# Two-layer modulated transformer: mixed attention, dense FFN, routed eight-expert layer

A Trainium2 kernel in Tile, and a series of changes to it. Each change is traced through the code, then its result is given.

Activations stay in SBUF in `X`, feature chunks by token columns, while weights stream in through `raw`, mostly on the sync queue. Most products run on TensorE with operands cut into a rounded high part and a remainder, written by ScalarE and VectorE and accumulated in PSUM. The second layer picks two experts per token; `rank` sorts the experts other than expert 0 by load, and `slots` gathers tokens with one-hot matmuls, runs seven hidden chunks per expert and scatters the gated results back into `X`. `experts` preloads nine weight tiles, then builds two alternative arms chosen by `long` and a third block for overflow. Dependencies between tiles and the release of pool slots order the engines.

## The inputs

The reference program's inputs, by name, type and shape:

~~~text
x: float32 [1, 256, 1024]
c: float32 [1, 1024]
ctx: float32 [1, 256, 1024]
c_ctx: float32 [1024]
w_ada: float32 [2, 1024, 6144]
b_ada: float32 [2, 6144]
g_norm1: float32 [2, 1024]
g_norm2: float32 [2, 1024]
w_in: float32 [2, 1024, 2816]
w_out: float32 [2, 1024, 1024]
attn_sink: float32 [2, 4]
ret_decay_logit: float32 [2, 2, 4]
ret_gn: float32 [2, 256]
diff_lambda: float32 [2, 4, 32]
diff_gn: float32 [2, 256]
conv_w: float32 [2, 4, 256]
conv_b: float32 [2, 256]
lru_wa: float32 [2, 2, 4, 64, 64]
lru_ba: float32 [2, 2, 256]
lru_wx: float32 [2, 2, 4, 64, 64]
lru_bx: float32 [2, 2, 256]
lru_lambda: float32 [2, 2, 256]
ffn_w1: float32 [1, 1024, 2816]
ffn_w3: float32 [1, 1024, 2816]
ffn_w2: float32 [1, 2816, 1024]
moe_router: float32 [1, 1024, 8]
moe_w1: float32 [1, 8, 1024, 3584]
moe_w3: float32 [1, 8, 1024, 3584]
moe_w2: float32 [1, 8, 3584, 1024]
final_norm: float32 [1024]
~~~

## The kernel

This version passes the check below. Parts that the changes do not touch are left out, as marked.

~~~python
import math
from contextlib import ExitStack, nullcontext
import numpy as np
import concourse.bass as bass
import concourse.tile as tile
from concourse import mybir
F32 = mybir.dt.float32
F32R = mybir.dt.float32r
I32 = mybir.dt.int32
U32 = mybir.dt.uint32
AF = mybir.ActivationFunctionType
ALU = mybir.AluOpType
AX = mybir.AxisListType
PSUM = bass.MemoryType.PSUM
P = 128
D = 1024
KT = D // P
NL = 256
NT = 512
HD = 64
WINDOW = 128
EPS = 1e-6
FF = 2816
NF = FF // P
HF = NF // 2
NE = 8
FE = 3584
NCH = FE // 512
CAPS = ((128,), (128, 64), (128,), (128,), (64,), (64,), (64,), (64,))
SHORT = ((64,), (128, 64), (128,), (64,), (64,), (64,), (64,), (64,))
ORDER = ((0, 7), (4, 3), (1, 1), (4, 4), (1, 1), (5, 4), (1, 1), (5, 3), (2, 7), (6, 1), (1, 1), (6, 4), (1, 1),
         (6, 2), (3, 7), (7, 2), (1, 1), (7, 3), (1, 1), (7, 2))
ORDER_SHORT = ((0, 3), (1, 1), (0, 3), (2, 1), (0, 1), (3, 2), (1, 1), (3, 3), (2, 1), (3, 2), (4, 1), (1, 1), (4, 3),
               (2, 1), (4, 3), (1, 1), (5, 3), (2, 1), (5, 3), (1, 1), (5, 1), (6, 2), (2, 1), (6, 3), (1, 1), (6, 2),
               (7, 1), (2, 1), (7, 3), (1, 1), (7, 1), (2, 1), (7, 2))
OVER = tuple(sum(c) for c in CAPS)
def paired(caps):
    return caps == (64,)
NEG = -1e30
GELU_C = math.sqrt(2.0 / math.pi)
_LC = {}
# ... lines 42 to 50 left out
NCST = _off
_TA = {n: i * P for i, n in enumerate(("ident", "ones", "half", "r64", "r32"))}
NTA = P * len(_TA)
_TR = {n: i * P for i, n in enumerate(("iota", "iota64", "fold"))}
NTR = P * len(_TR)
NTS = P + 32
_TM = {"ma": 0, "mb": P, "cosA": 256, "sinA": 512, "cosR": 768, "sinR": 1024, "cosD": 1280, "sinD": 1536}
NTM = 1792
TICKS = (((0,) * 8, 0, 1, 1), ((0,) * 8, 0, 1, 2))
class Net:
    def __init__(self, ctx, tc, I, out):
# ... lines 62 to 64 left out
        self.const = ctx.enter_context(tc.tile_pool(name="const", bufs=1))
        self.cst = self.const.tile([P, NCST], F32, name="cst")
        self.tab = self.const.tile([P, NTA], F32, name="tab")
        self.X = self.const.tile([P, KT, NT], F32, name="X")
        self.mod = [self.const.tile([P, 48, 2], F32, name=f"mod{l}") for l in range(2)]
        self.amp = [[self.const.tile([P, KT, 2], F32, name=f"amp{l}{i}") for i in range(2)] for l in range(2)]
        self.sc = self.const.tile([P, KT, 32], F32, name="sc")
        nc.sync.dma_start(self.cst, I["cst"])
        nc.sync.dma_start(self.tab, I["tab"])
        for h in range(2):
            nc.sync.dma_start(self.X[:, 4 * h:4 * h + 4], I["xT"][:, 4 * h:4 * h + 4])
        self.nr = [0, 0]
        self.bg = []
        self.extra = None
        self.wide = 0
        self.pre = {}
        self.ring = []
        self.ndq = 0
    def acopy(self, o, i):
        self.nc.scalar.activation(o, i, AF.Copy)
    def nm(self, s):
        self.uid += 1
        return f"{s}_{self.uid}"
    def c(self, name, l=0, i=None, n=1):
        o, w = _LC[l, name]
        return self.cst[:, o:o + w] if i is None else self.cst[:, o + i:o + i + n]
    def t(self, name, n=P):
        if name in _TR:
            return self.tabr[:, _TR[name]:_TR[name] + n]
        return self.tab[:, _TA[name]:_TA[name] + n]
    def stile(self, tag, dt, base, i):
        n = self.nr[i]
        self.nr[i] += 1
        more = self.extra[1 + i] if self.extra else 0
        own = n % (base + more) >= base
        pool, bufs, t = (self.extra[0], more, tag + "x") if own else (self.stream, base, tag)
        return pool, dict(tag=t, bufs=bufs)
    def dq(self):
        self.ndq += 1
        return self.nc.scalar if self.ndq <= 8 and self.ndq % 2 else self.nc.sync
    def raw(self, src, n=2048):
        if self.ring:
            t = self.ring[self.nr[0] % len(self.ring)]
            self.nr[0] += 1
        else:
            pool, kw = self.stile("raw", F32, 3, 0)
            t = pool.tile([P, 2048], F32, name=self.nm("raw"), **kw)
        self.dq().dma_start(t[:, :n], src)
        return t
    def wtile(self, name):
        pool, kw = self.stile("w", F32R, 3, 1)
        return pool.tile([P, 2048], F32R, name=self.nm(name), **kw)
    def split(self, t, n=2048, step=1024):
        if self.wide:
            hi, lo = self.wtile("whi"), self.wtile("wlo")
            for c in range(0, n, self.wide):
                c = slice(c, c + self.wide)
                self.nc.scalar.activation(hi[:, c], t[:, c], AF.Copy)
                self.nc.vector.tensor_sub(lo[:, c], t[:, c], hi[:, c].bitcast(F32))
# ... lines 124 to 133 left out
    def weights(self, src, n=2048, step=1024):
        return self.split(self.raw(src, n), n, step)
    def to_parts(self, hi, lo, src):
        self.nc.scalar.activation(hi, src, AF.Copy)
        return self.nc.vector.tensor_sub(lo, src, hi.bitcast(F32))
    def mm3(self, out, lhi, llo, rhi, rlo, first, last):
        mm = self.nc.tensor.matmul
        mm(out, llo, rhi, start=first, stop=False)
        mm(out, lhi, rlo, start=False, stop=False)
        mm(out, lhi, rhi, start=False, stop=last)
    def silu_c(self):
        nc = self.nc
        nc.vector.memset(self.sc, 0.0)
        cc = self.c("c")
        th = self.const.tile([P, 16], F32, name="thc")
        nc.scalar.activation(th, cc, AF.Tanh, scale=0.5)
        nc.vector.scalar_tensor_tensor(th, th, 1.0, cc, ALU.add, ALU.mult)
        nc.vector.tensor_scalar(self.sc[:, :, 0:2], th.rearrange("p (k s) -> p k s", s=2), 0.5, None, ALU.mult)
    def scratch(self, pool, bufs):
        return lambda name: pool.tile([P, 512], F32, tag="t", name=self.nm(name), bufs=bufs)
    def ada(self, l, g, scratch):
        nc = self.nc
        st = {}
        def step(k):
            if k == 0:
                st["ps"] = self.ps.tile([P, 512], F32, tag="ada", name=self.nm("ada"), bufs=1)
            w = self.raw(self.I["ada"][l, g, k])
            for j in range(4):
                nc.tensor.matmul(st["ps"][32 * j:32 * j + 32, :], self.sc[:, k, :], w[:, j * 512:(j + 1) * 512],
                                 start=k == 0, stop=k == KT - 1)
        def last():
            sb = scratch()("adas")
            nc.scalar.activation(sb, st["ps"], AF.Copy)
            pt = self.ps.tile([P, 512], F32, tag="tp", name=self.nm("adat"))
# ... lines 168 to 181 left out
    def ada_first(self, b, scratch):
        nc = self.nc
        ps = self.ps.tile([P, 512], F32, tag="ada", name=self.nm("ada"), bufs=1)
        for h in range(2):
            w = self.raw(self.I["ada0"][b, h])
            for j in range(4):
                nc.tensor.matmul(ps[32 * j:32 * j + 32, :], self.sc[:, 4 * h + j, :], w[:, j * 512:(j + 1) * 512],
# ... lines 189 to 191 left out
        pt = self.ps.tile([P, 512], F32, tag="tp", name=self.nm("adat"))
        for c in range(4):
            nc.tensor.transpose(pt[:, c * P:(c + 1) * P], sb[:, c * P:(c + 1) * P], self.t("ident"))
        r = self.const.tile([P, 4, 2], F32, tag="rs", name=self.nm("adar"), bufs=2)
# ... lines 196 to 203 left out
    def tick(self, n=1):
        for _ in range(n):
            if self.bg:
                self.bg.pop(0)()
    def mcol(self, l, i, k, s):
        return self.mod[l][:, i * 8 + k, s:s + 1]
    def squares(self, k, n, pool):
        nc = self.nc
        sq = pool("nsq" if k else "nacc")
        nc.scalar.activation(sq[:, :n], self.X[:, k, :n], AF.Square)
        if k:
            nc.vector.tensor_add(self.acc[:, :n], self.acc[:, :n], sq[:, :n])
        else:
            self.acc = sq
    def rstd(self, n, pool):
        return self.inv_rms(self.acc, n, 1.0 / D, 1, pool)
    def inv_rms(self, sq, n, scale, halves, pool):
# ... lines 221 to 224 left out
        pc = self.ps.tile([P, 512], F32, tag="tp", name=self.nm("nms"))
        for t in range(nt):
            nc.tensor.matmul(pc[:, t * halves:(t + 1) * halves], sq[:, t * P:(t + 1) * P], cols, start=True, stop=True)
        r = self.const.tile([P, 8], F32, tag="rs", name=self.nm("rs"), bufs=2)
        nc.scalar.activation(r[:, :nt * halves], pc[:, :nt * halves], AF.Sqrt, bias=self.c("eps"), scale=scale)
        nc.vector.reciprocal(r[:, :nt * halves], r[:, :nt * halves])
        pr = self.ps.tile([P, 512], F32, tag="tp", name=self.nm("nrb"))
# ... lines 232 to 241 left out
    def modulate(self, l, i, n, hhi, hlo, r, k, tmp):
        nc = self.nc
        y = tmp()
        for s in range(n // NL):
            c = slice(s * NL, (s + 1) * NL)
            a, b = self.amp[l][i][:, k, s:s + 1], self.mcol(l, 3 * i, k, s)
            nc.vector.scalar_tensor_tensor(y[:, c], self.X[:, k, c], a, r[:, c], ALU.mult, ALU.mult)
            nc.scalar.activation(hhi[:, k, c], y[:, c], AF.Identity, bias=b)
            nc.vector.scalar_tensor_tensor(hlo[:, k, c], y[:, c], b, hhi[:, k, c].bitcast(F32), ALU.add, ALU.subtract)
    def mixers(self, l, r=None):
# ... lines 252 to 254 left out
        with ExitStack() as cx:
            mp = cx.enter_context(tc.tile_pool(name=f"mix{l}", bufs=1))
            hhi = self.hp.tile([P, KT, NT], F32R, tag="hhi", name=f"hhi{l}")
            hlo = self.hp.tile([P, KT, NT], F32R, tag="hlo", name=f"hlo{l}")
            self.tm = mp.tile([P, NTM], F32, name=f"tm{l}")
            bd = mp.tile([P, 8, P], F32, name=f"bd{l}")
            self.mp = mp
            mk = {"o": lambda: mp.tile([P, KT, NT], F32, tag="o", name=self.nm("o")),
                  "V": lambda: mp.tile([P, 4, 640], F32, tag="V", name=self.nm("V"))}
# ... lines 264 to 301 left out
            def proj(w, i, n):
                hi, lo = w[i]
                ps = self.ps.tile([P, 512], F32, tag="mm", name=self.nm("pp"))
                for k in range(KT):
                    s = slice(k * P, (k + 1) * P)
                    self.mm3(ps[:, :n], hi[:, s], lo[:, s], hhi[:, k, :n], hlo[:, k, :n], k == 0, k == KT - 1)
                return ps
            def pair(j, n):
                w = self.weights(I["win"][l, j])
                self.tick(TICKS[l][0][j])
                return [proj(w, i, n) for i in range(2)]
# ... lines 313 to 328 left out
            ohi = self.hp.tile([P, KT, NT], F32R, tag="hhi", name=f"ohi{l}")
            olo = self.hp.tile([P, KT, NT], F32R, tag="hlo", name=f"olo{l}")
            for k in range(KT):
                self.to_parts(ohi[:, k, :nq], olo[:, k, :nq], o[:, k, :nq])
            for j in range(4):
                w = self.weights(I["wout"][l, j])
                for i in range(2):
                    m = 2 * j + i
                    hi, lo = w[i]
                    ps = self.ps.tile([P, 512], F32, tag="mm", name=self.nm("po"))
# ... lines 339 to 347 left out
    def vproj(self, l, ch, hhi, hlo):
        nc = self.nc
        mm = nc.tensor.matmul
        pv = [self.ps.tile([P, 512], F32, tag=t, name=self.nm("pv")) for t in ("mm", "mm", "sc", "sc")]
        for k0 in range(0, KT, 2):
            if k0 % 4 == 0:
                w = self.weights(self.I["winv"][l, ch, k0 // 4], 1280, 640)
            V = yield
# ... lines 356 to 366 left out
    def residual(self, l, i, m, ps, n):
        for s in range(n // NL):
            sl = slice(s * NL, (s + 1) * NL)
            self.nc.vector.scalar_tensor_tensor(self.X[:, m, sl], ps[:, sl], self.mcol(l, i, m, s),
                                                self.X[:, m, sl], ALU.mult, ALU.add)
    SLOTS = dict(qk=10, a=8, p=5, pt=3, n=3, hn=2)
    def T(self, name, tag="a"):
        return self.mp.tile([P, 520], F32, tag=tag, name=self.nm(name), bufs=self.SLOTS[tag])[:, :512]
    def S(self, name, n=1, bufs=4):
        return self.mp.tile([P, n], F32, tag=f"s{n}", name=self.nm(name), bufs=bufs)
    def softplus_neg(self, out, z, n):
        nc = self.nc
        w = self.mp.tile([P, 5, n], F32, tag="spn", name=self.nm("spn"), bufs=2)
# ... lines 380 to 394 left out
    def small(self, l):
        nc, mp = self.nc, self.mp
        r = {}
        sp2 = mp.tile([P, 2, 4], F32, name=f"sp2{l}")
# ... lines 399 to 402 left out
        hb = mp.tile([P, 8], F32, name=f"hb{l}")
# ... lines 404 to 406 left out
        lg = mp.tile([P, 4, 8], F32, name=f"lg{l}")
# ... lines 408 to 412 left out
        lam = mp.tile([P, 4], F32, name=f"lam{l}")
        dl2 = mp.tile([P, 2, 32], F32, name=f"dl2{l}")
# ... lines 415 to 422 left out
        gn = mp.tile([P, 4], F32, name=f"gn{l}")
# ... lines 424 to 427 left out
    def decay(self, h, lg, dist):
        nc = self.nc
        dpos, dneg, dl = dist
        W = []
# ... lines 432 to 444 left out
    def tmv(self, name):
        return self.tm[:, _TM[name]:_TM[name] + NL]
    def rope(self, ps, n, scale, kind, rot):
# ... lines 448 to 450 left out
        pr = self.ps.tile([P, 512], F32, tag="tp", name=self.nm("rot"))
# ... lines 452 to 457 left out
    def silu_in(self, ps, n):
        nc = self.nc
        g = self.T("sg", "qk")
        nc.scalar.activation(g[:, :n], ps[:, :n], AF.Tanh, scale=0.5)
        nc.vector.scalar_tensor_tensor(g[:, :n], g[:, :n], 1.0, ps[:, :n], ALU.add, ALU.mult)
        return g
    def gelu_in(self, ps, n):
        nc = self.nc
        y, z = self.T("gy"), self.T("gz", "n")
        nc.scalar.activation(y[:, :n], ps[:, :n], AF.Copy)
        nc.scalar.activation(z[:, :n], ps[:, :n], AF.Square)
        nc.vector.tensor_scalar(z[:, :n], z[:, :n], 0.044715, 1.0, ALU.mult, ALU.add)
        nc.vector.tensor_mul(z[:, :n], z[:, :n], y[:, :n])
        nc.scalar.activation(z[:, :n], z[:, :n], AF.Tanh, scale=GELU_C)
        nc.vector.scalar_tensor_tensor(y[:, :n], z[:, :n], 1.0, y[:, :n], ALU.add, ALU.mult)
        return y
    def lru_in(self, l, j, ps):
        nc = self.nc
        xp = self.mp.tile([P, 520], F32, tag="a", name=self.nm("xp"), bufs=self.SLOTS["a"])
# ... lines 477 to 487 left out
    def lru(self, l, j, u, gl, bd, cols, o, full):
# ... lines 489 to 491 left out
        for d in range(2):
            th = []
            for g in range(2):
                ps = self.ps.tile([P, 512], F32, tag="sc", name=self.nm("gate"))
# ... lines 496 to 523 left out
    def head_rstd(self, y, n):
        nc = self.nc
        sq = self.T("hq", "hn")
        nc.scalar.activation(sq[:, :n], y[:, :n], AF.Square)
        return self.inv_rms(sq, n, 1.0 / HD, 2, lambda name: self.T(name, "n"))
    def transpose_p(self, ps, nk):
        nc = self.nc
        out = []
        for i0 in range(0, nk, 2):
            pt = self.ps.tile([P, 512], F32, tag="tp", name=self.nm("ptp"))
# ... lines 534 to 540 left out
        return out
    def blocks(self, full):
        return [(0, 0, 4), (P, 0, 4)] + ([(2 * P, NL, 2), (3 * P, NL, 2)] if full else [])
    def pv(self, po, q0, k0, nk, pts, V, vcols):
        for i in range(nk):
            for hd, vcol in enumerate(vcols):
                c = (2 * (i % 2) + hd) * P
                self.nc.tensor.matmul(po[hd * HD:(hd + 1) * HD, q0:q0 + P], V[:, k0 // P + i, vcol:vcol + HD],
                                      pts[i // 2][:, c:c + P], start=i == 0, stop=i == nk - 1)
    def diff(self, l, q, k, V, cols, o, full):
        nc = self.nc
        n = NT if full else NL
        for j in range(2):
            po = self.ps.tile([P, 512], F32, tag="acc", name=self.nm("do"), bufs=1)
            for q0, k0, nk in self.blocks(full):
                w = nk * P
                pw = []
                for h in (2 * j, 2 * j + 1):
                    pm = []
                    mx = self.S("mx", 8, 6)
                    for m in range(2):
                        r = (h % 2) * HD + 32 * m
                        ps = self.ps.tile([P, 512], F32, tag="sc", name=self.nm("ds"))
# ... lines 564 to 583 left out
    def swa(self, l, q, k, V, cols, o, full):
# ... lines 585 to 587 left out
        for j in range(2):
            po = self.ps.tile([P, 512], F32, tag="acc", name=self.nm("ao"), bufs=1)
            r = j * HD
            for bi, (q0, k0, nk) in enumerate(self.blocks(full)):
                w = nk * P
                pw = []
                for h in (2 * j, 2 * j + 1):
                    ps = self.ps.tile([P, 512], F32, tag="sc", name=self.nm("as"))
# ... lines 596 to 614 left out
    def retention(self, l, q, k, g, V, cols, o, full):
# ... lines 616 to 622 left out
        for j in range(2):
            po = self.ps.tile([P, 512], F32, tag="acc", name=self.nm("ro"), bufs=1)
            for h in (2 * j, 2 * j + 1):
                r = (h % 2) * HD
                W = self.decay(h, cols["lg"], dist)
                self.tick(TICKS[l][2])
                for qs, keys in [(0, ((0, 0), (1, 0), (2, 1), (3, 1)))] + ([(NL, ((2, 0), (3, 0)))] if full else []):
                    for i, (kt, tb) in enumerate(keys):
                        if i % 2 == 0:
                            ps = self.ps.tile([P, 512], F32, tag="sc", name=self.nm("rs"))
# ... lines 633 to 646 left out
    def ffn(self, l):
        nc, I = self.nc, self.I
        with self.tc.tile_pool(name="ffn", bufs=1) as fp:
            hhi = self.hp.tile([P, KT, NT], F32R, tag="hhi", name="fhhi")
            hlo = self.hp.tile([P, KT, NT], F32R, tag="hlo", name="fhlo")
# ... lines 652 to 660 left out
            for hf in range(2):
                uhi = fp.tile([P, HF, NT], F32R, tag="uhi", name=f"uhi{hf}")
                ulo = fp.tile([P, HF, NT], F32R, tag="ulo", name=f"ulo{hf}")
                f = 0
                while f < HF:
                    nf = 2 if f == 0 else 1
                    w = [self.weights(I["ffn13"][hf * HF + f + i]) for i in range(nf)]
                    pss = [[self.ps.tile([P, 512], F32, tag=t, name=self.nm("pf")) for t in ("mm", "sc")] for _ in range(nf)]
# ... lines 669 to 675 left out
                    for i in range(nf):
                        u = fp.tile([P, NT], F32, tag="u", name=self.nm("u"), bufs=2)
# ... lines 678 to 682 left out
                for m in range(KT):
                    w = self.weights(I["ffn2"][hf, m], HF * P)
                    ps = self.ps.tile([P, 512], F32, tag=("mm", "sc")[m % 2], name=self.nm("pf2"))
# ... lines 686 to 694 left out
    def route_start(self, l):
        nc, rp = self.nc, self.rp
        st = self.rt = {}
        mk = st["mk"] = lambda name, shape, dt=F32: rp.tile(shape, dt, name=name)
# ... lines 699 to 703 left out
        def step(half):
# ... lines 705 to 708 left out
            pt = self.ps.tile([P, 512], F32, tag="ada", name=self.nm("sht"), bufs=1)
# ... lines 710 to 714 left out
            pb = self.ps.tile([P, 512], F32, tag="ada", name=self.nm("shr"), bufs=1)
# ... lines 716 to 723 left out
    def route_step(self, l, m):
        nc, st = self.nc, self.rt
        x = self.X[:, m, :NL]
        if m == 0:
            st["lg"] = [self.ps.tile([P, 512], F32, tag="tp", name=self.nm("lgt")) for _ in range(2)]
            st["zt"] = [self.ps.tile([P, 512], F32, tag=t, name=self.nm("zt"), bufs=n)
# ... lines 730 to 743 left out
    def route(self, l):
# ... lines 745 to 748 left out
        ps = self.ps.tile([P, 512], F32, tag="mm", name=self.nm("rss"))
# ... lines 750 to 754 left out
        M = mk("M", [P, 2, NE])
# ... lines 756 to 767 left out
        ps = self.ps.tile([P, 512], F32, tag="mm", name="cnt")
        MM = M.rearrange("p t e -> p (t e)")
# ... lines 770 to 772 left out
        nc.vector.tensor_scalar(pm, M, -4096.0, 4096.0, ALU.mult, ALU.add)
        self.rows(0, M[:, :, 0])
        nc.vector.tensor_add(pm, pm, ps[:, 0:16].rearrange("p (t e) -> p t e", t=2))
        nc.vector.tensor_add(pm[:, 1], pm[:, 1], ps[:, 16:24])
        tot = mk("tot", [P, 2, NE])
        nc.vector.tensor_copy(tot.rearrange("p t e -> p (t e)"), ps[:, 16:32])
        st["top"], st["fx"] = (mx, oh, w), fx
        st["lists"] = tot, pm, gate
        self.spos, self.sgate = ([[v[:, tt, 0:1]] for tt in T2] for v in (pm, gate))
    def rows(self, half, after):
        nc, st = self.nc, self.rt
        late = st["mk"](f"late{half}", [P, 2])
        nc.vector.scalar_tensor_tensor(late, after, 0.0, st["rs"], ALU.mult, ALU.add)
        for tt in range(2):
            xs = self.X[:, 4 * half:4 * half + 4, NL + tt * P:NL + (tt + 1) * P]
            zt = st["zt"][2 * tt + half].rearrange("p (k c) -> p k c", k=4)
            ins = nc.vector.scalar_tensor_tensor(xs, zt, late[:, tt:tt + 1], xs, ALU.mult, ALU.add)
        return ins
    def gates(self):
        nc, st = self.nc, self.rt
        T2 = range(2)
        mx, oh, w = st["top"]
        gate = st["lists"][2]
        for tt in T2:
            nc.vector.tensor_sub(w[tt][:, 0:1], mx[tt][:, 1:2], mx[tt][:, 0:1])
            nc.scalar.activation(w[tt][:, 1:2], w[tt][:, 0:1], AF.Exp)
            nc.vector.tensor_scalar(w[tt][:, 2:3], w[tt][:, 1:2], 1.0, None, ALU.add)
            nc.vector.reciprocal(w[tt][:, 2:3], w[tt][:, 2:3])
            nc.vector.tensor_mul(w[tt][:, 3:4], w[tt][:, 1:2], w[tt][:, 2:3])
            nc.vector.tensor_scalar(oh[tt][:, 0], st["tab"][:, P:P + 8], st["fx"][tt][:, 0:1], w[tt][:, 2:3],
                                    ALU.is_equal, ALU.mult)
            nc.vector.scalar_tensor_tensor(gate[:, tt], oh[tt][:, 1], w[tt][:, 3:4], oh[tt][:, 0], ALU.mult, ALU.add)
    def rank(self):
        nc, st = self.nc, self.rt
        mk, tab = st["mk"], st["tab"]
        io8, low = tab[:, P:P + 8], tab[:, P + 8:P + 16]
        over, short = tab[:, P + 16:P + 24], tab[:, P + 24:P + 32]
        tot, pm, gate = st["lists"]
        key, cmp, rank = mk("key", [P, NE]), mk("cmp", [P, NE, NE]), mk("rank", [P, NE])
        nc.vector.tensor_scalar(key, low, 1e-3, None, ALU.mult)
        ln = mk("len", [P, NE])
        nc.vector.tensor_add(ln, tot[:, 0], tot[:, 1])
        nc.vector.tensor_add(key, key, ln)
        kf = key.unsqueeze(1).to_broadcast([P, NE, NE])
        ke = key.unsqueeze(2).to_broadcast([P, NE, NE])
        nc.vector.tensor_tensor(cmp, kf, ke, ALU.is_gt)
        nc.vector.reduce_sum(rank, cmp, AX.X)
        perm = mk("perm", [P, NE, NE])
        nc.vector.tensor_tensor(perm, rank.unsqueeze(1).to_broadcast([P, NE, NE]),
                                io8.unsqueeze(2).to_broadcast([P, NE, NE]), ALU.is_equal)
        def by_slot(name, v):
            tmp = mk(name + "_t", [P, NE, NE])
            nc.vector.tensor_mul(tmp, perm, v.unsqueeze(1).to_broadcast([P, NE, NE]))
            r = mk(name, [P, NE])
            nc.vector.reduce_sum(r, tmp, AX.X)
            return r
        order = by_slot("order", io8)
        count = by_slot("count", ln)
        self.oi, self.ci = mk("oi", [P, NE], I32), mk("ci", [P, NE + 2], I32)
        nc.vector.tensor_copy(self.oi, order)
        more = mk("more", [P, NE + 2])
        for c, v in ((NE + 1, short), (NE, over)):
            nc.vector.tensor_sub(more[:, :NE], count, v)
            nc.vector.tensor_scalar(more[:, :NE], more[:, :NE], 0.0, None, ALU.max)
            nc.vector.reduce_sum(more[:, c:c + 1], more[:, :NE], AX.X)
        nc.vector.tensor_copy(self.ci, more)
        self.rows(1, self.rt["lists"][1][:, :, 0])
        self.gates()
        for n, v, at in (("sp", pm, self.spos), ("sg", gate, self.sgate)):
            for tt in range(2):
                r = by_slot(f"{n}{tt}", v[:, tt])
                at[tt] += [r[:, q:q + 1] for q in range(1, NE)]
    def places(self, s, base, width):
        nc, mo = self.nc, self.mo
        G = mo.tile([P, 2, P], F32, tag="G", name=self.nm("G"), bufs=2)
        sp = mo.tile([P, 4], F32, tag="spb" if s == 1 else "sp", name=self.nm("spb"),
                     bufs=2 if s == 1 else 3)
        for tt in range(2):
            at = self.spos[tt][s]
            if base:
                nc.vector.tensor_scalar(sp[:, tt:tt + 1], at, float(-base), None, ALU.add)
                at = sp[:, tt:tt + 1]
            nc.vector.tensor_scalar(G[:, tt], self.t("iota" if width == P else "iota64"), at, None, ALU.is_equal)
        return G, sp
    def gather(self, s, base, width, first=False, whole=False):
        nc, mo, aux = self.nc, self.mo, self.aux
        big = "b" if s == 1 else ""
        G, sp = self.places(s, base, width)
        GT = mo.tile([P, NL], F32R, tag="GT" + big, name=self.nm("GT"), bufs=2 if big else 3)
        if whole:
            xs = [mo.tile([P, KT, 64], F32, tag="xn", name=self.nm("xn"), bufs=2)]
        else:
            xs = [mo.tile([P, KT, P], F32R, tag=f"x{i}{big}{width if big else ''}", name=self.nm("xg"),
                          bufs=1 if big else 2) for i in range(2 if width == P else 1)]
        nk = 512 // width
        for part in range(KT // nk):
            pool, tag = (self.hpp, "h") if part and first else (aux, "x")
            px = pool.tile([P, 512], F32, tag=tag, name=self.nm("px"))
            for k in range(nk):
                kk = part * nk + k
                for tt in range(2):
                    nc.tensor.matmul(px[:, k * width:(k + 1) * width], self.X[:, kk, NL + tt * P:NL + (tt + 1) * P],
                                     G[:, tt, :width], start=tt == 0, stop=tt == 1)
            v = px.rearrange("p (k c) -> p k c", k=nk)
            sl = slice(part * nk, (part + 1) * nk)
            if whole:
                self.acopy(xs[0][:, sl], v)
            elif width == P:
                self.to_parts(xs[0][:, sl], xs[1][:, sl], v)
            else:
                self.to_parts(xs[0][:, sl, :64], xs[0][:, sl, 64:], v)
        pt = aux.tile([P, 512], F32, tag="x", name=self.nm("gt"))
        for tt in range(2):
            nc.tensor.transpose(pt[:, tt * P:(tt + 1) * P], G[:, tt], self.t("ident"))
        for tt in range(2):
            nc.tensor.matmul(pt[:, NL:NL + 1], G[:, tt], self.sgate[tt][s], start=tt == 0, stop=tt == 1)
        self.acopy(GT, pt[:, :NL])
        nc.vector.tensor_copy(sp[:, 2:3], pt[:, NL:NL + 1])
        return xs, GT, sp[:, 2:3]
    def combine(self, l, n, y, GT, gc, last=False):
        nc, mo = self.nc, self.mo
        yh = mo.tile([P, 512], F32R, tag="yh", name=self.nm("yh"), bufs=2)
        yl = mo.tile([P, 512], F32R, tag="yl", name=self.nm("yl"), bufs=2)
        nc.scalar.activation(yh, y, AF.Copy, scale=gc)
        nc.vector.scalar_tensor_tensor(yl, y, gc, yh.bitcast(F32), ALU.mult, ALU.subtract)
        for m2 in range(2):
            pool, tag = (self.hpp, "h") if last else (self.aux, "x")
            pc = pool.tile([P, 512], F32, tag=tag, name=self.nm("pc"))
            for i in range(2):
                m = 2 * m2 + i
                ms = slice(m * P, (m + 1) * P)
                nc.tensor.matmul(pc[:, i * NL:(i + 1) * NL], yl[:, ms], GT, start=True, stop=False)
                nc.tensor.matmul(pc[:, i * NL:(i + 1) * NL], yh[:, ms], GT, start=False, stop=True)
            for i in range(2):
                self.residual(l, 5, 4 * n + 2 * m2 + i, pc[:, i * NL:(i + 1) * NL], NL)
    def combine_pair(self, l, y, GT, gc, last=False):
        nc, mo = self.nc, self.mo
        yh = mo.tile([P, 512], F32R, tag="yh", name=self.nm("yh"), bufs=2)
        yl = mo.tile([P, 512], F32R, tag="yl", name=self.nm("yl"), bufs=2)
        nc.scalar.activation(yh, y, AF.Copy, scale=gc)
        nc.vector.scalar_tensor_tensor(yl, y, gc, yh.bitcast(F32), ALU.mult, ALU.subtract)
        for n in range(2):
            r = slice(n * 64, (n + 1) * 64)
            for m2 in range(2):
                pool, tag = (self.hpp, "h") if last else (self.aux, "x")
                pc = pool.tile([P, 512], F32, tag=tag, name=self.nm("pc"))
                for i in range(2):
# ... lines 920 to 925 left out
    def part(self, expert, j, i):
        if isinstance(expert, int) and (j, i) in self.pre:
            return self.pre.pop((j, i))
        return self.raw(self.I["moe"][expert, j, i])
    def up_pair(self, expert, j, kh, x, ps):
        mm = self.nc.tensor.matmul
        ws = [self.part(expert, j, 2 * wi + kh) for wi in range(2)]
        for kk in range(4):
            for wi in range(2):
                mm(ps[64 * wi:64 * wi + 64], x[:, 4 * kh + kk], ws[wi][:, kk * 512:(kk + 1) * 512],
                   start=kh + kk == 0, stop=kh == 1 and kk == 3)
    def hidden_pair(self, a):
        nc, mo = self.nc, self.mo
        pt = self.hpp.tile([P, 512], F32, tag="h", name=self.nm("ht"))
# ... lines 940 to 942 left out
        h = mo.tile([P, 4, 64], F32, tag="hn", name=self.nm("hn"), bufs=2)
# ... lines 944 to 946 left out
    def down_pair(self, expert, j, h, y):
        mm = self.nc.tensor.matmul
        ws = [self.part(expert, j, 4 + n) for n in range(2)]
        for f in range(4):
            for n in range(2):
                mm(y[64 * n:64 * n + 64], h[:, f], ws[n][:, f * 512:(f + 1) * 512],
                   start=j == 0 and f == 0, stop=j == NCH - 1 and f == 3)
    def up(self, expert, j, wi, kh, blocks, pss):
        mm = self.nc.tensor.matmul
        if kh == 0:
            pss += [self.hpp.tile([P, 512], F32, tag="h", name=self.nm("ph")) for _ in blocks]
        ws = self.split(self.part(expert, j, 2 * wi + kh))
        for ps, (xs, *_) in zip(pss, blocks):
            todo = [(x, i, kk) for x in range(len(xs)) for i in range(2) for kk in range(4) if x + i < 2]
            todo.sort(key=lambda t: (t[2], t[0], -t[1]))
            for x, i, kk in todo:
                mm(ps, xs[x][:, 4 * kh + kk], ws[kk // 2][i][:, kk % 2 * 512:(kk % 2 + 1) * 512],
                   start=kh == 0 and (x, i, kk) == todo[0], stop=kh == 1 and (x, i, kk) == todo[-1])
    def hidden(self, acts):
        nc, mo = self.nc, self.mo
        parts = []
        for a in acts:
            pt = self.hpp.tile([P, 512], F32, tag="h", name=self.nm("ht"))
            hh = mo.tile([P, 4, P], F32R, tag="hh", name=self.nm("hh"), bufs=2)
            if len(a) == 1:
                for i in range(4):
                    nc.tensor.transpose(pt[:, i * P:(i + 1) * P], a[0][:, i * P:(i + 1) * P], self.t("ident"))
                hl = mo.tile([P, 4, P], F32R, tag="hl", name=self.nm("hl"), bufs=2)
                self.to_parts(hh, hl, pt.rearrange("p (f c) -> p f c", f=4))
                parts.append((hh, hl))
            else:
                for q in range(2):
                    for i in range(4):
                        nc.tensor.matmul(pt[:, q * 256 + i * 64:q * 256 + (i + 1) * 64], a[q][:, i * P:(i + 1) * P],
                                         self.t("fold", 64), start=True, stop=True)
                m = mo.tile([P, 256], F32, tag="nm", name=self.nm("nm"), bufs=1)
                nc.scalar.activation(m, pt[:, :256], AF.Silu)
                nc.vector.tensor_mul(m, m, pt[:, 256:])
                self.to_parts(hh[:, :, :64], hh[:, :, 64:], m.rearrange("p (f c) -> p f c", f=4))
                parts.append((hh,))
        return parts
    def down(self, expert, j, n, parts, y, first, last):
        mm = self.nc.tensor.matmul
        ws = self.split(self.part(expert, j, 4 + n))
        for b, hs in enumerate(parts):
            yn = y(b)
            todo = [(x, i, f) for x in range(len(hs)) for i in range(2) for f in range(4) if x + i < 2]
            todo.sort(key=lambda t: (t[2], t[0], -t[1]))
            for x, i, f in todo:
                mm(yn, hs[x][:, f], ws[f // 2][i][:, f % 2 * 512:(f % 2 + 1) * 512],
                   start=first and (x, i, f) == todo[0], stop=last and (x, i, f) == todo[-1])
    def ytile(self):
        return self.yp.tile([P, 512], F32, tag="y", name=self.nm("y"))
    def slots(self, l, steps, order, caps, base=0, first=False):
        nc, mo = self.nc, self.mo
        state, todo = {}, None
        def start(s):
            if s not in state:
                state[s] = dict(blocks=[self.gather(s, base + b * P, w, first and not state, paired(caps[s]))
                                        for b, w in enumerate(caps[s])])
        def hidden(todo):
            s, j, acts = todo
            return s, j, self.hidden_pair(acts) if paired(caps[s]) else self.hidden(acts)
        def finish(todo, n):
            s, j, parts = todo
            st = state[s]
            if paired(caps[s]):
                if n:
                    return
                if j == 0:
                    st["y"] = self.ytile()
                self.down_pair(order[s], j, parts, st["y"])
                if j == NCH - 1:
                    self.combine_pair(l, st["y"], *st["blocks"][0][1:], last=s == steps[-1][0])
                return
            if len(st["blocks"]) == 1:
                if j == n == 0:
                    st["y"] = [self.ytile() for _ in range(2)]
                self.down(order[s], j, n, parts, lambda b: st["y"][n], j == 0, j == NCH - 1)
                if j == NCH - 1:
                    self.combine(l, n, st["y"][n], *st["blocks"][0][1:], last=s == steps[-1][0])
                return
            ys = []
            def temp(b):
                ys.append(self.ytile())
                return ys[b]
            if j == n == 0:
                st["acc"] = [mo.tile([P, D], F32, tag="yacc", name=self.nm("yacc"), bufs=2) for _ in parts]
            self.down(order[s], j, n, parts, temp, True, True)
            for acc, y, b in zip(st["acc"], ys, st["blocks"]):
                c = acc[:, n * 512:(n + 1) * 512]
                if j == 0:
                    nc.vector.tensor_copy(c, y)
                else:
                    nc.vector.tensor_add(c, c, y)
                if j == NCH - 1:
                    self.combine(l, n, c, *b[1:])
        for i, (s, j) in enumerate(steps):
            start(s)
            blocks = state[s]["blocks"]
            acts = []
            if todo:
                todo = hidden(todo)
            end = i == len(steps) - 1
            if paired(caps[s]):
                ps = self.hpp.tile([P, 512], F32, tag="h", name=self.nm("ph"))
                x = blocks[0][0][0]
                self.up_pair(order[s], j, 0, x, ps)
                if todo and not end:
                    finish(todo, 0)
                self.up_pair(order[s], j, 1, x, ps)
                a = mo.tile([P, 512], F32, tag="act", name=self.nm("act"), bufs=4)
                self.acopy(a, ps)
# ... lines 1060 to 1063 left out
                todo = (s, j, a)
                if i + 3 < len(steps):
                    start(steps[i + 3][0])
                continue
            pss = []
            for kh in range(2):
                self.up(order[s], j, 0, kh, blocks, pss)
            for ps, b in zip(pss, blocks):
                a = mo.tile([P, 512], F32, tag="act", name=self.nm("act"), bufs=4)
                nc.scalar.activation(a, ps, AF.Silu if len(b[0]) > 1 else AF.Copy)
                acts.append([a])
            pss = []
            self.up(order[s], j, 1, 0, blocks, pss)
            if todo and not end:
                finish(todo, 0)
            self.up(order[s], j, 1, 1, blocks, pss)
            for a, ps, b in zip(acts, pss, blocks):
                if len(b[0]) > 1:
                    nc.vector.tensor_mul(a[0], a[0], ps)
                else:
                    a.append(mo.tile([P, 512], F32, tag="act", name=self.nm("act"), bufs=4))
# ... lines 1085 to 1089 left out
            todo = (s, j, acts)
            if i + 3 < len(steps):
                start(steps[i + 3][0])
        todo = hidden(todo)
        for n in range(2):
            finish(todo, n)
    def experts(self, cx, l, ps):
        nc, tc = self.nc, self.tc
        pool = lambda name, bufs, **kw: cx.enter_context(tc.tile_pool(name=name, bufs=bufs, **kw))
        mo = self.mo = pool("moe", 1, reuse_waits="tile")
        self.extra = (mo, 6, 1)
        mk = lambda tag, bufs, shape, dt: mo.tile(shape, dt, tag=tag, name=self.nm("first"), bufs=bufs)
        mk("G", 2, [P, 2, P], F32)
        mk("GT", 3, [P, NL], F32R)
        mk("sp", 3, [P, 4], F32)
        self.ring = [mo.tile([P, 2048], F32, name=self.nm("raw")) for _ in range(6)]
        self.ring += [self.stream.tile([P, 2048], F32, tag="raw", name=self.nm("raw"), bufs=3) for _ in range(3)]
        self.nr[0] = 0
        pre = {(i // 6, j): self.raw(self.I["moe"][0, i // 6, j]) for i, j in enumerate((0, 2, 1, 3, 4, 5, 0, 2, 1))}
        mk("x0", 2, [P, KT, P], F32R)
        mk("x1", 2, [P, KT, P], F32R)
        mk("act", 4, [P, 512], F32)
        mk("nm", 1, [P, 256], F32)
        self.tabr = mo.tile([P, NTR], F32, name="tabr2")
        mk("wx", 1, [P, 2048], F32R)
        nc.sync.dma_start(self.tabr, self.I["tabr"])
        self.rank()
        ps.close()
        self.yp = pool("yp", 4, space=PSUM, reuse_waits="tile")
        self.hpp = pool("hpp", 3, space=PSUM, reuse_waits="tile")
        self.aux = pool("aux", 1, space=PSUM, reuse_waits="tile")
        order = {0: 0}
        for s in range(1, NE):
            order[s] = nc.values_load(self.oi[0:1, s:s + 1], engines=[mybir.EngineType.SP], min_val=0, max_val=NE - 1)
        def all_slots(caps, chunks):
            steps = []
            nxt = [0] * NE
            for e, n in chunks:
                steps += [(e, nxt[e] + i) for i in range(n)]
                nxt[e] += n
            assert nxt == [NCH] * NE
            self.pre = dict(pre)
            self.slots(l, steps, order, caps, first=True)
            self.finish()
        long = nc.values_load(self.ci[0:1, NE + 1:NE + 2], min_val=0, max_val=2 * NL)
        with tc.If(long > 0) as c:
            all_slots(CAPS, ORDER)
        with c.Else():
            all_slots(SHORT, ORDER_SHORT)
        more = nc.values_load(self.ci[0:1, NE:NE + 1], min_val=0, max_val=2 * NL)
        with tc.If(more > 0):
            for s in range(NE):
                n = nc.values_load(self.ci[0:1, s:s + 1], min_val=0, max_val=NL)
                with tc.If(n > 0):
                    self.slots(l, [(s, j) for j in range(NCH)], order, ((P,),) * NE, OVER[s])
            self.finish()
    def finish(self):
        nc, mo = self.nc, self.mo
        mk = lambda name: mo.tile([P, 2, NL], F32, tag="act", name=self.nm(name), bufs=4)
        pc = self.ytile()
        for k in range(0, KT, 2):
            sq = mk("fq")
            nc.scalar.activation(sq, self.X[:, k:k + 2, :NL], AF.Square)
            if k == 0:
                d = self.const.tile([P, 8], F32, tag="rs", name=self.nm("rs"), bufs=2)
                nc.scalar.activation(d[:, :1], sq[:, 0, :1], AF.Sqrt)
            for i in range(2):
                nc.tensor.matmul(pc[:, :NL], self.t("ones"), sq[:, i], start=k + i == 0, stop=k + i == KT - 1)
        r = mk("fr")[:, 0]
        nc.scalar.activation(r, pc[:, :NL], AF.Sqrt, bias=self.c("eps"), scale=1.0 / D)
        nc.vector.reciprocal(r, r)
        for k in range(0, KT, 2):
            o = mk("fo")
            for i in range(2):
                nc.vector.scalar_tensor_tensor(o[:, i], self.X[:, k + i, :NL], self.c("final", 0, k + i), r,
                                               ALU.mult, ALU.mult)
            nc.sync.dma_start(self.out[:, k:k + 2], o)
def backbone(ctx, tc, I, out, stop=None, dump=None):
    net = Net(ctx, tc, I, out)
    net.rp = ctx.enter_context(tc.tile_pool(name="route", bufs=1))
    net.stream = ctx.enter_context(tc.tile_pool(name="stream", bufs=2))
    p = ExitStack()
    net.ps = p.enter_context(tc.tile_pool(name="psg", bufs=2, space=PSUM))
    with tc.tile_pool(name="hp", bufs=1) as net.hp:
# ... lines 1174 to 1186 left out
        if stop == 2:
            tc.nc.sync.dma_start(dump, net.X)
            p.close()
            return
    with ExitStack() as b:
        net.experts(b, 1, p)
def _feat(v, n):
    return np.ascontiguousarray(np.asarray(v).reshape(n, P).T)
def _constants():
# ... lines 1196 to 1222 left out
    def put(name, ang, rep):
        tm[:, _TM["cos" + name]:][:, :NL] = np.tile(np.cos(ang).astype(f).T, (rep, 1))
        tm[:, _TM["sin" + name]:][:, :NL] = np.tile(np.sin(ang).astype(f).T, (rep, 1))
    def axial(dim):
        row = np.repeat(np.arange(NL // 64, dtype=f), 64)
        col = np.tile(np.arange(64, dtype=f), NL // 64)
        n = dim // 4
        inv = (f(10000.0) ** (-np.arange(n, dtype=f) / f(n))).astype(f)
        return np.concatenate([row[:, None] * inv, col[:, None] * inv], axis=-1)
# ... lines 1232 to 1246 left out
    def put(l, name, v):
        o, w = _LC[l, name]
        cst[:, o:o + w] = v
# ... lines 1250 to 1307 left out
def kernel(**inputs):
# ... lines 1309 to 1312 left out
    for name, v in layout(inputs).items():
        arrays[f"in_{name}"] = v
        I[name] = nc.dram_tensor(f"in_{name}", v.shape, mybir.dt.from_np(v.dtype), kind="ExternalInput").ap()
    out = nc.dram_tensor("out_0", (P, KT, NL), F32, kind="ExternalOutput").ap()
# ... lines 1317 to 1322 left out
~~~

## The check

Each version is built for the chip and then run in the instruction-level simulator with its race detector on. The run must end, and the outputs must be finite and agree with the reference within bounds. A version can fail by a data race (a PSUM bank conflict among them), a semaphore race, a deadlock, NaN or inf, wrong values, a read of memory that it has not written, or a refusal by the build. The simulator fills memory that was never written with NaN and refuses most reads of bytes that still belong to an earlier tile. Tile gives a tile its slot at its first write; tiles of one tag take their slots in the order in which the code first writes them, while other ready work may be reordered; a deadlock over slots is found when the kernel is built.

## Change 1, to the kernel above

~~~diff
--- before.py
+++ after.py
@@ -997,12 +997,16 @@
                    start=first and (x, i, f) == todo[0], stop=last and (x, i, f) == todo[-1])
     def ytile(self):
         return self.yp.tile([P, 512], F32, tag="y", name=self.nm("y"))
-    def slots(self, l, steps, order, caps, base=0, first=False):
+    def slots(self, l, steps, order, caps, base=0, first=None):
         nc, mo = self.nc, self.mo
         state, todo = {}, None
         def start(s):
+            if s and len(self.spos[0]) == 1:
+                self.rank()
+            if s not in order:
+                order[s] = nc.values_load(self.oi[0:1, s:s + 1], engines=[mybir.EngineType.SP], min_val=0, max_val=NE - 1)
             if s not in state:
-                state[s] = dict(blocks=[self.gather(s, base + b * P, w, first and not state, paired(caps[s]))
+                state[s] = dict(blocks=[self.gather(s, base + b * P, w, None if state else first, paired(caps[s]))
                                         for b, w in enumerate(caps[s])])
         def hidden(todo):
             s, j, acts = todo
@@ -1091,8 +1095,10 @@
             if i + 3 < len(steps):
                 start(steps[i + 3][0])
         todo = hidden(todo)
+        self.wide = 1024
         for n in range(2):
             finish(todo, n)
+        self.wide = 2048
     def experts(self, cx, l, ps):
         nc, tc = self.nc, self.tc
         pool = lambda name, bufs, **kw: cx.enter_context(tc.tile_pool(name=name, bufs=bufs, **kw))
~~~

The change lets `start` call `rank` and load missing `order` entries on demand, passes `first` on as None by default, and sets `wide` around the closing `finish` calls. Two things are to be checked: whether `spos` and `order` are complete before any conditional arm calls `start`, and whether `split` fills every column its matmuls read, within the available `w` slots, at each value of `wide`.

`route` puts one entry per token half into `self.spos`, and `rank` appends entries for `q` from 1 to 7, which makes eight. `experts` calls `self.rank()` ahead of every conditional block, and its loop fills `order[1]` to `order[7]` beside `{0: 0}`. Inside an arm, `len(self.spos[0]) == 1` and `s not in order` are false for all eight slots, so neither new body is traced. `gather` uses its flag only in `part and first`, where None and False act alike.

The closing `finish` calls reach `split` through `down`; paired slots use `down_pair`, which takes unsplit weights. `up` and `down` pass no `n`, so it is 2048. At `wide` 1024 the slices are 0 to 1023 and 1024 to 2047; at 2048 one slice covers all. At 0 the branch is not entered, and the diff does not touch the other path.

Either nonzero value takes two of four slots, three `w` and one `wx`. A slot's previous tile lies in an earlier split whose matmuls are already in the code, so its release waits for nothing later.

Verdict: it passes the check.

Result: the version passed the check.

## Change 2, to the kernel above

~~~diff
--- before.py
+++ after.py
@@ -1102,9 +1102,7 @@
         mk("G", 2, [P, 2, P], F32)
         mk("GT", 3, [P, NL], F32R)
         mk("sp", 3, [P, 4], F32)
-        self.ring = [mo.tile([P, 2048], F32, name=self.nm("raw")) for _ in range(6)]
-        self.ring += [self.stream.tile([P, 2048], F32, tag="raw", name=self.nm("raw"), bufs=3) for _ in range(3)]
-        self.nr[0] = 0
+        mk("rawx", 6, [P, 2048], F32)
         pre = {(i // 6, j): self.raw(self.I["moe"][0, i // 6, j]) for i, j in enumerate((0, 2, 1, 3, 4, 5, 0, 2, 1))}
         mk("x0", 2, [P, KT, P], F32R)
         mk("x1", 2, [P, KT, P], F32R)
~~~

The change removes the fixed `ring` in `experts`, so `raw` takes a new `raw` or `rawx` tile for each load, with `nr[0]` no longer reset. Two things are to be checked: whether the nine `pre` loads occupy nine distinct slots from whatever `nr[0]` holds, and whether the `pre` tiles still own their slots wherever the `If` and `Else` arms read them.

`self.ring` stays the empty list of `__init__`, so every `raw` call takes a new tile through `stile`. With three base and six extra buffers the choice depends on `n % 9`. Nine consecutive values of `nr[0]` hit each residue once, whatever the start. The `pre` loads therefore occupy nine distinct slots: six of six in `rawx`, three of three in `raw`.

`all_slots` runs once per arm and sets `self.pre = dict(pre)` each time, so both arms read the same nine tiles. A release depends on all readers of its tile, and some of these stand in the `Else` arm. No `pre` slot can come free while the `CAPS` arm is being scheduled.

That arm soon needs one. `pre` holds parts 0 to 5 of chunk 0 and 0, 2, 1 of chunk 1; `self.up(order[s], j, 1, 1, blocks, pss)` on chunk 1 wants part 3 and calls `self.raw`. The load waits for a slot, the slot for readers in the `Else` arm, that arm for the end of the `CAPS` arm, and that end for this load. The kernel deadlocks at build.

Verdict: it deadlocks.

Result: the version deadlocked.

~~~text
DeadlockException: Deadlock detected!
Tile raw_1147_7601 (needed by I-7602, InstDMACopy from kernel.py::112) is waiting for a slot of tag 'rawx' of pool 'moe' (bufs=6); all of that tag's slots are held by raw_1098_7217, raw_1099_7219, raw_1100_7221, raw_1101_7223, raw_1102_7225, raw_1103_7227.
Tile raw_1173_7754 (needed by I-7755, InstDMACopy from kernel.py::112) is waiting for a slot of tag 'raw' of pool 'stream' (bufs=3); all of that tag's slots are held by raw_1104_7229, raw_1105_7231, raw_1106_7233.
If the tiles on a line above must be live at the same time, raise bufs= for their tag or give some of them another tag.
  line 1315, in kernel: with tile.TileContext(nc) as tc, ExitStack() as ctx:
~~~

## Change 3, to the kernel above

~~~diff
--- before.py
+++ after.py
@@ -78,7 +78,6 @@
         self.extra = None
         self.wide = 0
         self.pre = {}
-        self.ring = []
         self.ndq = 0
     def acopy(self, o, i):
         self.nc.scalar.activation(o, i, AF.Copy)
@@ -103,12 +102,8 @@
         self.ndq += 1
         return self.nc.scalar if self.ndq <= 8 and self.ndq % 2 else self.nc.sync
     def raw(self, src, n=2048):
-        if self.ring:
-            t = self.ring[self.nr[0] % len(self.ring)]
-            self.nr[0] += 1
-        else:
-            pool, kw = self.stile("raw", F32, 3, 0)
-            t = pool.tile([P, 2048], F32, name=self.nm("raw"), **kw)
+        pool, kw = self.stile("raw", F32, 3, 0)
+        t = pool.tile([P, 2048], F32, name=self.nm("raw"), **kw)
         self.dq().dma_start(t[:, :n], src)
         return t
     def wtile(self, name):
@@ -836,8 +831,6 @@
             nc.vector.tensor_scalar(more[:, :NE], more[:, :NE], 0.0, None, ALU.max)
             nc.vector.reduce_sum(more[:, c:c + 1], more[:, :NE], AX.X)
         nc.vector.tensor_copy(self.ci, more)
-        self.rows(1, self.rt["lists"][1][:, :, 0])
-        self.gates()
         for n, v, at in (("sp", pm, self.spos), ("sg", gate, self.sgate)):
             for tt in range(2):
                 r = by_slot(f"{n}{tt}", v[:, tt])
@@ -1102,9 +1095,7 @@
         mk("G", 2, [P, 2, P], F32)
         mk("GT", 3, [P, NL], F32R)
         mk("sp", 3, [P, 4], F32)
-        self.ring = [mo.tile([P, 2048], F32, name=self.nm("raw")) for _ in range(6)]
-        self.ring += [self.stream.tile([P, 2048], F32, tag="raw", name=self.nm("raw"), bufs=3) for _ in range(3)]
-        self.nr[0] = 0
+        mk("rawx", 6, [P, 2048], F32)
         pre = {(i // 6, j): self.raw(self.I["moe"][0, i // 6, j]) for i, j in enumerate((0, 2, 1, 3, 4, 5, 0, 2, 1))}
         mk("x0", 2, [P, KT, P], F32R)
         mk("x1", 2, [P, KT, P], F32R)
@@ -1114,6 +1105,7 @@
         mk("wx", 1, [P, 2048], F32R)
         nc.sync.dma_start(self.tabr, self.I["tabr"])
         self.rank()
+        self.rows(1, self.rt["lists"][1][:, :, 0])
         ps.close()
         self.yp = pool("yp", 4, space=PSUM, reuse_waits="tile")
         self.hpp = pool("hpp", 3, space=PSUM, reuse_waits="tile")
~~~

The change replaces `ring` with rotating `raw` and `rawx` tiles, takes `rows(1, ...)` and `gates()` out of `rank`, and calls `rows(1, ...)` after `rank` in `experts`. Two things are to be checked: whether the `pre` tiles still own their slots in both the `If` and `Else` arms, and whether `gate` holds its final weights before `by_slot` and `gather` read it.

Without `ring`, the nine `pre` loads go through `stile("raw", F32, 3, 0)`, where `n % (base + more) >= base` is `n % 9 >= 3`. Consecutive `n` gives six tiles in `rawx` and three in `raw`, which fills both tags. `all_slots` copies `pre` in each arm, so each tile has readers under `tc.If(long > 0)` and under `c.Else()`, and its release must wait for both sets.

In the `CAPS` arm expert 0 finds the six parts of chunk 0 and parts 0, 1 and 2 of chunk 1 in `pre`. For part 3 of chunk 1 `part` calls `self.raw`, a tenth tile against nine held slots. This load needs a release, the release needs the `Else` arm's readers, those come after the `CAPS` arm ends, and that arm cannot end without the load.

The moved `rows(1, ...)` still runs once, ahead of every `gather`. `self.gates()` is deleted, though, and neither `rank` nor `experts` calls it before `by_slot` reads `gate`. By the printed lines this second fault leaves `gate` without its final weights; the slot circle already stops the build.

Verdict: it deadlocks.

Result: the version deadlocked.

~~~text
DeadlockException: Deadlock detected!
Tile raw_1147_7587 (needed by I-7588, InstDMACopy from kernel.py::107) is waiting for a slot of tag 'rawx' of pool 'moe' (bufs=6); all of that tag's slots are held by raw_1098_7217, raw_1099_7219, raw_1100_7221, raw_1101_7223, raw_1102_7225, raw_1103_7227.
Tile raw_1173_7740 (needed by I-7741, InstDMACopy from kernel.py::107) is waiting for a slot of tag 'raw' of pool 'stream' (bufs=3); all of that tag's slots are held by raw_1104_7229, raw_1105_7231, raw_1106_7233.
If the tiles on a line above must be live at the same time, raise bufs= for their tag or give some of them another tag.
  line 1309, in kernel: with tile.TileContext(nc) as tc, ExitStack() as ctx:
~~~
